# A change to a kernel

A Trainium2 kernel in raw Bass. Each change is traced through the code before it is run; then its result is given, and at the end why.

## The inputs

From the reference program:

~~~python
D_MODEL = 1024
BATCH = 1
SEQ = 256
DEPTH = 2
N_MIXERS = 2
N_POOL_LAYERS = (DEPTH + 1) // 2
N_ATTN_LAYERS = DEPTH // 2
POOL_WINDOWS = (2, 4, 8, 16)
POOL_GROUPS = len(POOL_WINDOWS)
POOL_CH = D_MODEL // POOL_GROUPS
ATTN_PATTERNS = ((128, 1), (512, 4), (2048, 16))
N_ATTN_GROUPS = len(ATTN_PATTERNS)
HEAD_DIM = 64
N_HEADS = D_MODEL // HEAD_DIM
Q_BLOCK = 128
N_EXPERTS = 64
TOP_K = 8
N_EXPERT_GROUPS = 8
TOPK_GROUPS = 4
D_EXPERT = 256
D_SHARED = 256
ROUTED_SCALE = 2.5
EXPERT_ROWS = 256
ALPHA = (2 * DEPTH) ** 0.25
BETA = (8 * DEPTH) ** -0.25
LN_EPS = 1e-5
kernel_name = "hybrid_pool_dilated_attn_moe_deepnorm"
F32 = jnp.float32
_drawn_inputs = setup_inputs
def setup_inputs(seed: int = 0) -> dict:
    key = jax.random.key(seed)
    ks = jax.random.split(key, 22)
    D = D_MODEL
    def nrm(k, shape, std):
        return jax.random.normal(k, shape, F32) * std
    return {
        "x": nrm(ks[0], (BATCH, SEQ, D), 1.0),
        "c": nrm(ks[1], (BATCH, D), 1.0),
        "ada_w": nrm(ks[2], (DEPTH, D, 6 * D), 0.2 * D ** -0.5),
        "ada_b": nrm(ks[3], (DEPTH, 6 * D), 0.02),
        "pool_w_in": nrm(ks[4], (N_POOL_LAYERS, D, D), D ** -0.5),
        "pool_w_grp": nrm(ks[5], (N_POOL_LAYERS, POOL_GROUPS, POOL_CH, POOL_CH), POOL_CH ** -0.5),
        "pool_scale": 1.0 + nrm(ks[6], (N_POOL_LAYERS, D), 0.1),
        "pool_w_out": nrm(ks[7], (N_POOL_LAYERS, D, D), BETA * D ** -0.5),
        "attn_w_in": nrm(ks[8], (N_ATTN_LAYERS, D, N_ATTN_GROUPS * 3 * D), D ** -0.5),
        "attn_w_out": nrm(ks[9], (N_ATTN_LAYERS, D, D), BETA * D ** -0.5),
        "ln1_g": 1.0 + nrm(ks[10], (DEPTH, D), 0.05),
        "ln1_b": nrm(ks[11], (DEPTH, D), 0.02),
        "router_w": nrm(ks[12], (DEPTH, D, N_EXPERTS), D ** -0.5),
        "router_b": nrm(ks[13], (DEPTH, N_EXPERTS), 0.01),
        "exp_w_gu": nrm(ks[14], (DEPTH, N_EXPERTS, D, 2 * D_EXPERT), D ** -0.5),
        "exp_w_down": nrm(ks[15], (DEPTH, N_EXPERTS, D_EXPERT, D), BETA * D_EXPERT ** -0.5),
        "sh_w_gu": nrm(ks[16], (DEPTH, D, 2 * D_SHARED), D ** -0.5),
        "sh_w_down": nrm(ks[17], (DEPTH, D_SHARED, D), BETA * D_SHARED ** -0.5),
        "ln2_g": 1.0 + nrm(ks[18], (DEPTH, D), 0.05),
        "ln2_b": nrm(ks[19], (DEPTH, D), 0.02),
    }
def setup_inputs(seed=0):
    import zlib
    import numpy as np
    out = dict(_drawn_inputs(seed))
    spreads = {}
    factors = {}
    for name, (base, spread) in spreads.items():
        noise = np.random.default_rng([zlib.crc32(name.encode()), seed]).standard_normal(out[name].shape)
        drawn = base * np.exp(spread * noise) if base else spread * noise
        out[name] = __import__('jax').numpy.asarray(drawn.astype(out[name].dtype))
    for name, factor in factors.items():
        out[name] = (out[name] * factor).astype(out[name].dtype)
    return out
~~~

## The kernel

This version passes the check below. Parts that the changes do not touch are left out, as marked.

~~~python
import math
from contextlib import ExitStack
import numpy as np
import concourse.bass as bass
from concourse import mybir
F32 = mybir.dt.float32
F32R = mybir.dt.float32r
BF16 = mybir.dt.bfloat16
I32 = mybir.dt.int32
ALU = mybir.AluOpType
ACT = mybir.ActivationFunctionType
AX = mybir.AxisListType
P = 128
D = 1024
KD = D // P
T = 256
TT = T // P
LAYERS = 2
MODS = 6
# ... lines 20 to 22 left out
NG = 3
DILATIONS = (1, 4, 16)
STEPS = (128, 128, 128)
HD = 64
HEADS = 16
HB = 4
BATCHES = HEADS // HB
BCOL = HB * HD
# ... lines 31 to 37 left out
SLOTS = 64
QUAD = 4
NQ = E // QUAD
OCT = 2 * QUAD
# ... lines 42 to 45 left out
HALF = 512
UNIT = 2048
UNITS = 12
# ... lines 49 to 52 left out
COL_COND, COL_POOL, COL_BIAS, COL_NORM = 0, 8, 16, 80
COL_WORDS = 128
ADA_SLICES = 2 * MODS * LAYERS
# ... lines 56 to 89 left out
        self.engine, self.sem, self.n = engine, sem, 0
# ... lines 91 to 96 left out
def build(nc, a, out):
    ctx = ExitStack()
    with ctx:
        def sb(name, shape, dt=F32):
            return ctx.enter_context(nc.sbuf_tensor(name, shape, dt))
        def sem(name):
            return ctx.enter_context(nc.semaphore(name))
# ... lines 104 to 109 left out
        hT = sb("h_transposed", [P, KD, T])
# ... lines 111 to 115 left out
        cols = sb("columns", [P, COL_WORDS])
        scale = sb("h_scale", [P, 4, KD])
# ... lines 118 to 149 left out
        PS = ctx.enter_context(nc.psum_tensor("psum", [P, 8, HALF], F32))
# ... lines 151 to 153 left out
        def phase(name, byte, shape, dt=F32):
            return nc.alloc_sbuf_tensor_at(name, shape, dt, offset=arena + 4 * UNITS * UNIT + byte)
        def in_route(name, n, shape, dt=F32):
            return nc.alloc_sbuf_tensor_at(name, shape, dt, offset=at_route + 4 * TT * E * n)
        selm = in_route("selection_masked", 0, [P, TT, E])
        lgT = in_route("logits_T", 0, [P, T])
# ... lines 160 to 164 left out
        def in_weights(name, unit, shape, dt=F32, byte=0):
            return nc.alloc_sbuf_tensor_at(name, shape, dt, offset=arena + 4 * UNIT * unit + byte)
        XgT = [slots0, phase("slots_of_tokens1", 0, [P, KD, OCT * SLOTS])]
        at_hT = arena + 4 * (UNITS * UNIT + 12288 + TT * D + 2 * D + KD * OCT * SLOTS)
        tmp = phase("residual_or_h", 0, [P, TT, D])
        hsh = phase("shared_hidden", 8192, [P, TT, HID])
        HTs = phase("shared_hidden_T", 10240, [P, KH, T])
# ... lines 172 to 178 left out
        PT = phase("slots_T", 44032, [P, T], F32R)
        Pm = [phase("slot_matrix0", 45056, [P, TT, OCT * SLOTS], F32R),
              nc.alloc_sbuf_tensor_at("slot_matrix1", [P, TT, OCT * SLOTS], F32R, offset=at_hT + 4096)]
        zT = phase("window_means_T", 0, [P, KD, T])
        u = phase("pool_in", 16384, [P, TT, D])
        y1T = phase("pool_mixed_T", 24576, [P, KD, T])
        more_sums = phase("more_modulation_sums", 8192, [P, 2, HALF])
        w_grp = phase("pool_group_weights", 32768, [P, 4, 2, 2 * P])
        bands = phase("pool_bands", 40960, [P, TT, 4, T])
        ada_late = phase("modulation_weights", 32768, [P, KD, HALF])
        qkv = phase("qkv", 0, [P, 2, NG, 3, HALF])
# ... lines 190 to 197 stand in the diff
            return W[:, u0 * UNIT:(u0 + n) * UNIT]
        ada_slice = [(0, s) for s in (SC1, SH1)] * 2 + [(0, G1)] * 2 + [(0, s) for s in (SC2, SH2)] * 2 + [(0, G2)] * 2
        ada_slice += [(1, s) for s in (SC1, SH1)] * 2 + [(1, G1)] * 2 + [(1, s) for s in (SC2, SH2)] * 2 + [(1, G2)] * 2
        ada_place = [0, 2, 4, 6, "S", 0, 2, 4, 6, "S", "X", "S", 0, 2, 4, 6] + ["S"] * 8
        def ada_half(n):
            return n % 2 if ada_slice[n][1] in (G1, G2) else n % 4 // 2
        def ada_w(n):
            at = ada_place[n]
            if at == "S":
                return slots0
            if at == "X":
                return ada_late
            return units(at, 2).rearrange("p (k n) -> p k n", k=KD)
# ... lines 211 to 217 stand in the diff
            return acc[:, n % 2, :] if n >= 16 or n % 4 < 2 else more_sums[:, n % 4 - 2, :]
        def sums_free(n):
            return max(16, n - 1) if n >= 16 else max(0, n - 3)
        def stage_of(n):
            L, kind = ada_slice[n]
            return 2 * L + (kind in (SC2, SH2))
        w_in = [units(8 + 2 * i, 2).rearrange("p (k n) -> p k n", k=KD // 2) for i in range(2)]
        w_out = units(8, 4).rearrange("p (k n) -> p k n", k=KD)
        def gu_w(s):
            return units(3 * s, 2).rearrange("p (k n) -> p k n", k=KD)
# ... lines 228 to 237 stand in the diff
        ada_mm, ada_copied, ada_acc = sem("ada_mm"), sem("ada_copied"), sem("ada_accumulated")
        sum_mm, sum_read, gate_in = sem("ada_sum_mm"), sem("ada_sum_read"), [sem(f"gate_bias_in{i}") for i in range(2)]
        dve_steps, pool_steps = sem("dve_steps"), sem("pool_steps")
        h_ready, h_act = sem("h_chunk_ready"), sem("h_chunk_ready_act")
# ... lines 242 to 248 left out
        y_ready = sem("mixer_or_experts_ready")
        y_read = sem("y_read")
# ... lines 251 to 255 left out
        logits_mm, sig_ready, mask_ready, rank_mm, sel_used = (sem(n) for n in ("logits_mm", "sig_ready", "mask_ready", "rank_mm", "sel_used"))
        waves_ready = sem("waves_ready")
        sh_gu, sh_silu, sh_h, sh_T, sh_HT, sh_dn = (sem(n) for n in ("sh_gu", "sh_silu", "sh_h", "sh_T", "sh_HT", "sh_dn"))
        shw_in = sem("shared_in")
# ... lines 260 to 266 stand in the diff
        out_done = sem("out_done")
        class Loop:
            def __init__(self, L):
                self.gu_in = [sem(f"gu_in{L}_{s}") for s in range(QUAD)]
# ... lines 271 to 292 left out
        def proj_of_head(h):
            hb, hh = h // HB, h % HB
            if hb >= BATCHES - 2:
                before, after = ([0, 1], [2]) if hh == 0 else ([3, 4], [5]) if hh == 1 else ([6, 7], [8])
                if h >= HEADS - HB - 1:
                    return [], []
            else:
                before, after = [([0], [1]), ([2], [3]), ([4], [5]), ([6, 7], [8])][hh]
            return [9 * (hb + 1) + j for j in before], [9 * (hb + 1) + j for j in after]
        def scores_late(h):
            return h % HB == HB - 1 and h // HB < BATCHES - 2
        def out_of_head(h):
            return {HEADS - 5: (0, 1), HEADS - 4: (2, 3), HEADS - 3: (4, 5), HEADS - 2: (6,)}.get(h, ())
        def place(h):
            return h // HB, h % HB // 2, h % 2
# ... lines 308 to 314 stand in the diff
            return ((0, 2), (2, 4), (0, 2), (0, 2))[m][t]
        def hT_chunk(m, t, k):
            return PS[:, hT_bank(m, t) + k // 4, k % 4 * P:(k % 4 + 1) * P]
        def u_bank(half, t):
# ... lines 319 to 325 left out
        def o_in(v, h):
            hb, pair, it = place(h)
            return in_order(v, 2 * hb + pair)[:, 2 * it:2 * it + 2]
# ... lines 329 to 334 left out
        def gain(engine, ops, step, n, tiles=range(TT)):
# ... lines 336 to 341 left out
            for t in tiles:
                engine.wait_ge(norm_ready, TT * n + t + 1)
                step(ops.tensor_tensor(x[:, t], x[:, t], lnp[:, 0], ALU.mult))
                step.settle()
                ops.tensor_tensor(x[:, t], x[:, t], lnp[:, 1], ALU.add).then_inc(x_ready[t], 1)
            for t in tiles:
                engine.wait_ge(x_ready[t], n + 1)
        def slice_lower(ops, n):
            ops.tensor_tensor(wr[n % 3][:, 1], slice_w(n), wr[n % 3][:, 0].bitcast(F32), ALU.subtract).then_inc(w_lo, 1)
        @block.sync
        def _(sp):
# ... lines 353 to 355 left out
            sp.dma_start(cols[:, :], a["cols"]).then_inc(cols_in, 16)
# ... lines 357 to 360 left out
            sp.dma_start(units(8, 2), a["pool_w_in"][0]).then_inc(win_in[0], 16)
            load_ada(2)
            load_ada(3)
            sp.dma_start(units(10, 2), a["pool_w_in"][1]).then_inc(win_in[1], 16)
# ... lines 365 to 367 left out
            sp.wait_ge(ada_mm, 1)
            load_ada(5)
            sp.wait_ge(ada_mm, 2)
            load_ada(6)
            sp.wait_ge(first_u, 1)
            sp.dma_start(units(8, 2), a["pool_w_out"][0]).then_inc(wout_in[0], 16)
            sp.wait_ge(ada_mm, 3)
            load_ada(7)
            sp.wait_ge(u_mm, 4)
            sp.dma_start(units(10, 2), a["pool_w_out"][1]).then_inc(wout_in[1], 16)
            sp.wait_ge(ada_mm, 4)
# ... lines 379 to 386 left out
            def experts(L):
# ... lines 388 to 394 left out
                for e in range(3):
                    if L == 0:
                        sp.wait_ge(ada_acc, (3, 4, 5)[e])
                        if e == 2:
                            sp.wait_ge(ada_acc, 6)
                            load_ada(11)
                            sp.wait_ge(y_ready, 2 * TT)
# ... lines 402 to 422 left out
                nw = sp.value_load(waves[0:1, 0:1], min_val=1, max_val=T // SLOTS)
# ... lines 424 to 427 left out
                return nw
            nw = experts(0)
            def load_slice(n):
                if n < 9 * BATCHES:
# ... lines 432 to 438 stand in the diff
            halves_before = sp.value_load(waves[0:1, 2:3], min_val=E - 2, max_val=T // SLOTS * E - 2)
            halves = sp.snap(nw * E)
            sp.wait_ge(loops[0].gu_mm, before_last)
            load_ada(12)
            sp.wait_ge(loops[0].dn_mm, halves_before)
            load_ada(13)
            load_ada(14)
            sp.wait_ge(loops[0].gu_mm, pairs)
            load_slice(0)
            load_ada(15)
# ... lines 449 to 457 stand in the diff
                if n in GEMV_LOADS:
                    m = 17 + GEMV_LOADS.index(n)
                    sp.wait_ge(ada_acc, m - 10)
                    load_ada(m)
                sp.wait_ge(w_lo, n - RAW + 1)
                load_slice(n)
            sp.wait_ge(w_lo, SLICES)
            sp.wait_ge(o_ready, HEADS)
            shared(1)
            sp.wait_ge(y_ready, 6 * TT)
# ... lines 468 to 473 left out
        def _(pool):
# ... lines 475 to 487 left out
            pool.wait_ge(ada_mm, 3)
# ... lines 489 to 493 left out
            def lower_h(L):
                pool.wait_ge(y_ready, 2 * TT * (2 * L + 1))
# ... lines 496 to 498 left out
            def shared_hidden(L):
                for t in range(TT):
                    pool.wait_ge(sh_silu, TT * L + t + 1)
                    G.tensor_tensor(hsh[:, t], hsh[:, t], sgs[:, t], ALU.mult).then_inc(sh_h, 1)
            def first_values(L):
                lo = loops[L]
                if L == 0:
                    pool.wait_ge(ada_mm, 5)
                else:
                    pool.wait_ge(y_ready, 6 * TT)
# ... lines 509 to 516 left out
            pool.wait_ge(y_read, 2 * TT)
# ... lines 518 to 520 left out
            pool.wait_ge(y_read, 4 * TT)
            load_gate(1, 1)
            pool.wait_ge(proj_copied, 1)
            gain(pool, G, step, 1)
            load_norm(2)
            pool.wait_ge(o_ready, HEADS)
# ... lines 527 to 535 left out
        def _(act):
            copy = nc.scalar.copy
            act.wait_ge(cols_in, 16)
            nc.scalar.activation(csil[:, :], cols[:, COL_COND:COL_COND + KD], ACT.Silu).then_inc(cond_ready, 1)
            def ada_copy(n):
                act.wait_ge(ada_mm, ON_PE.index(n) + 1)
# ... lines 542 to 544 left out
            def modulated(m, t, half, mms):
                act.wait_ge(hT_mm, mms)
                for k in range(4 * half, 4 * half + 4):
                    last = nc.scalar.activation(hT[:, k, t * P:(t + 1) * P], hT_chunk(m, t, k), ACT.Identity,
                                                bias=shiftc[:, m, k:k + 1], scale=scale[:, m, k:k + 1])
# ... lines 550 to 552 left out
            for half in range(2):
                act.wait_ge(sum_read, 2 * half + 2)
# ... lines 555 to 565 left out
            for k in range(KD):
                act.wait_ge(y1_mm, k // 2 + 1)
                nc.scalar.activation(y1T[:, k, :], PS[:, y1_bank(k // 2), (k % 2) * T:(k % 2 + 1) * T], ACT.Copy,
                                     scale=cols[:, COL_POOL + k:COL_POOL + k + 1]).then_inc(y1_act, 1)
            def load_sqrt():
                nc.scalar.activation(unused[:, :], cst[:, C_ONE:C_ONE + 1], ACT.Sqrt)
            def norm(n, tiles=range(TT)):
                for t in tiles:
# ... lines 574 to 576 left out
                    nc.scalar.activation(x[:, t, :], tmp[:, t, :], ACT.Identity, bias=shift[:, t:t + 1],
                                         scale=rstd[:, t:t + 1]).then_inc(norm_ready, 1)
            def moe(L):
                lo = loops[L]
                m = 2 * L + 1
                def slots_act(b, k, bank):
                    return nc.scalar.activation(XgT[b][:, k, :], PS[:, bank, :], ACT.Identity,
                                                bias=shiftc[:, m, k:k + 1], scale=scale[:, m, k:k + 1])
# ... lines 585 to 591 left out
                act.wait_ge(sum_read, (10, 24)[L])
# ... lines 593 to 600 left out
                nc.scalar.activation(score[:, :, :], PS[:, BGU, T:T + TT * E].rearrange("p (t e) -> p t e", t=TT), ACT.Sigmoid).then_inc(sig_ready, 1)
# ... lines 602 to 612 left out
                nw = act.value_load(waves[0:1, 0:1], min_val=1, max_val=T // SLOTS)
                with act.Fori(0, nw) as w:
                    with act.Fori(0, NO // 2) as g:
                        for i in range(8):
# ... lines 617 to 624 left out
                            for half in range(2):
                                act.wait_ge(lo.dn_mm, n * 2 + (half + 1))
                                nc.scalar.activation(yw[:, 0, half * HALF:(half + 1) * HALF], PS[:, BD + half, :], ACT.Copy,
                                                     scale=wslot[:, 0:1]).then_inc(lo.yh, 1)
            moe(0)
            def slice_high(n):
                if n < SLICES:
                    act.wait_ge(raw_in[n % RAW], 16 * (n // RAW + 1))
                    if n >= 3:
                        act.wait_ge(proj_mm, n - 2)
                    copy(wr[n % 3][:, 0], slice_w(n)).then_inc(w_hi, 1)
# ... lines 636 to 643 left out
            act.wait_ge(sum_read, 16)
            for t in range(TT):
                act.wait_ge(hT_mm, 8 + 2 * t + 1)
                for k in range(4):
                    last = nc.scalar.activation(tmp[:, t, k * P:(k + 1) * P], hT_chunk(2, t, k), ACT.Identity,
                                                bias=shiftc[:, 2, k:k + 1], scale=scale[:, 2, k:k + 1])
# ... lines 650 to 652 left out
                for half in range(2):
                    ks = slice(4 * half, 4 * half + 4)
                    copy(tokens_in(hThi, ks, t), tokens_out(t, ks)).then_inc(hT_act, 1)
            slice_high(1)
            slice_high(2)
# ... lines 658 to 665 stand in the diff
                slice_high(n + 3)
            def mixed_high(b):
                act.wait_ge(o_ready, HB * (b + 1))
                copy(hThi[:, 2 * b:2 * b + 2], mixedT[:, 2 * b:2 * b + 2]).then_inc(hT_act, 1)
            def softmax(h):
# ... lines 671 to 675 left out
                for j in range(2):
                    nc.scalar.activation(sp_[:, j], sp_[:, j], ACT.Copy, scale=zinv[:, j:j + 1]).then_inc(p_ready, 1)
            for n in range(9):
                projected(n)
            softmax(0)
            for h in range(HEADS):
                before, after = proj_of_head(h)
                for n in before:
                    projected(n)
                act.wait_ge(t_mm, h + 1)
                copy(pT[:, 0], PS[:, 2, :]).then_inc(pT_act, 1)
                if h < HEADS - 1 and not scores_late(h):
                    softmax(h + 1)
                for n in after:
                    projected(n)
                if scores_late(h):
                    softmax(h + 1)
                if h == HEADS - HB - 1:
                    mixed_high(BATCHES - 2)
                if h >= HEADS - HB:
                    act.wait_ge(o_mm, h + 1)
                    copy(o_in(hThi, h), o_out()).then_inc(hT_act, 1)
                if h == HEADS - HB:
# ... lines 699 to 703 left out
        def _(dve):
# ... lines 705 to 711 left out
            V.tensor_tensor(ident2[:, :], ident[:, 0:E], ident[:, E:P], ALU.add)
            V.memset(onesb, 1.0).then_inc(ident_ready, 1)
            def gemv(n, part=None):
                if part in (None, 0):
                    dve.wait_ge(*loaded(n))
                    dve.wait_ge(sum_mm, sums_free(n))
                for k in range(KD) if part is None else range(4 * part, 4 * part + 4):
                    if k == 0:
                        last = V.tensor_scalar(sums(n), ada_w(n)[:, 0, :], csil[:, 0:1], None, ALU.mult)
                    else:
                        last = V.scalar_tensor_tensor(sums(n), ada_w(n)[:, k, :], csil[:, k:k + 1], sums(n),
                                                      ALU.mult, ALU.add)
                    if k == KD - 1:
                        last.then_inc(ada_acc, 1)
                    else:
                        step(last)
                        step.settle()
            def ada_final(n):
                dve.wait_ge(sum_mm, n + 1)
                L, kind = ada_slice[n]
                half = ada_half(n)
                if kind in (G1, G2):
                    i = 0 if kind == G1 else 1
                    dve.wait_ge(gate_in[i], 16 * (L + 1))
                    g = gate[:, i, half * HALF:(half + 1) * HALF]
                    V.scalar_tensor_tensor(g, PS[:, sum_bank(n), :], 1.0, g, ALU.add, ALU.add).then_inc(sum_read, 1)
                    return
                m = stage_of(n)
                ks = slice(4 * half, 4 * half + 4)
                at = COL_BIAS + (2 * m + (kind in (SH1, SH2))) * KD + 4 * half
                bias = cols[:, at:at + 4]
                total = PS[:, sum_bank(n), 0:4]
                at = COL_NORM + 2 * (m - 1) * KD + 4 * half
                if m == 0:
                    if kind == SC1:
                        V.scalar_tensor_tensor(scale[:, 0, ks], total, 1.0, bias, ALU.add, ALU.add).then_inc(sum_read, 1)
                    else:
                        V.tensor_tensor(shiftc[:, 0, ks], total, bias, ALU.add).then_inc(sum_read, 1)
                elif kind in (SC1, SC2):
                    step(V.scalar_tensor_tensor(modc[:, :], total, 1.0, bias, ALU.add, ALU.add))
                    step.settle()
                    step(V.tensor_tensor(scale[:, m, ks], modc[:, :], cols[:, at:at + 4], ALU.mult))
                    V.tensor_tensor(shiftc[:, m, ks], modc[:, :], cols[:, at + KD:at + KD + 4], ALU.mult).then_inc(sum_read, 1)
                else:
                    dve.wait_ge(sum_read, n)
                    step(V.tensor_tensor(shiftc[:, m, ks], shiftc[:, m, ks], bias, ALU.add))
                    step.settle()
                    V.tensor_tensor(shiftc[:, m, ks], total, shiftc[:, m, ks], ALU.add).then_inc(sum_read, 1)
# ... lines 760 to 765 left out
            for half in range(2):
                for n in (2 * half, 2 * half + 1):
                    ada_final(n)
                dve.wait_ge(sum_read, 2 * half + 2)
# ... lines 770 to 778 left out
            def residual(n, t, b):
# ... lines 780 to 782 left out
                dve.wait_ge(y_ready, count)
                V.tensor_tensor(y, y, gate[:, n % 2, c], ALU.mult).then_inc(y_read, 1)
                dve.wait_ge(y_read, count)
# ... lines 786 to 788 left out
            def variance(n, t):
# ... lines 790 to 792 left out
                V.tensor_scalar(mv[:, t, 1:2], mv[:, t, 1:2], EPS, None, ALU.add).then_inc(var_ready, 1)
            def deviation(n, t):
# ... lines 795 to 797 left out
                V.scalar_tensor_tensor(shift[:, t:t + 1], mv[:, t, 0:1], -1.0, rstd[:, t:t + 1], ALU.mult, ALU.mult).then_inc(stat_ready, 1)
            def norm(n):
                dve.wait_ge(sum_read, (6, 12, 18, 24)[n])
# ... lines 801 to 820 left out
            def route(L):
                dve.wait_ge(rb_in, 16 * (L + 1))
                dve.wait_ge(sig_ready, L + 1)
                V.tensor_tensor(sel[:, :, :], score[:, :, :], bc_t(rb[:, :]), ALU.add).then_inc(sel_used, 1)
# ... lines 825 to 872 left out
                for t in range(TT):
                    step(V.tensor_scalar(sel[:, t], sel[:, t], wrec[:, t:t + 1], ROUTED_SCALE, ALU.mult, ALU.mult))
# ... lines 875 to 883 left out
                step(V.scalar_tensor_tensor(rank[:, :, 0:E], PS[:, BGU, 0:TT * E].rearrange("p (t e) -> p t e", t=TT), 1.0,
                                            mask[:, :, :], ALU.add, ALU.mult))
                step(V.tensor_reduce(most[:, :], PS[:, BGU, TT * E:(TT + 1) * E], AX.X, ALU.max))
                step.settle()
                step(V.tensor_scalar(rank[:, :, 0:E], rank[:, :, 0:E], -1.0, None, ALU.add))
                step(V.tensor_scalar(more[:, :], most[:, :], float(SLOTS), 1.0, ALU.is_gt, ALU.add))
                step.settle()
                step(V.tensor_scalar(rank[:, :, E:EPAD], rank[:, :, 0:EPAD - E], -float(SLOTS), None, ALU.add))
                step(V.scalar_tensor_tensor(more[:, :], most[:, :], 2.0 * SLOTS, more[:, :], ALU.is_gt, ALU.add))
                step.settle()
                step(V.scalar_tensor_tensor(more[:, :], most[:, :], 3.0 * SLOTS, more[:, :], ALU.is_gt, ALU.add))
                step.settle()
                V.tensor_scalar(waves[:, 1:2], more[:, :], float(E // 2), -1.0, ALU.mult, ALU.add)
                V.tensor_scalar(waves[:, 2:3], more[:, :], float(E), -2.0, ALU.mult, ALU.add)
# ... lines 898 to 905 left out
            def moe(L):
                lo = loops[L]
                m = 2 * L + 1
                def slots_dve(b, k, bank):
                    return V.tensor_scalar(XgT[b][:, k, :], PS[:, bank, :], scale[:, m, k:k + 1], shiftc[:, m, k:k + 1], ALU.mult, ALU.add)
                dve.wait_ge(sum_read, (10, 24)[L])
# ... lines 912 to 914 left out
                copy(lgT[:, :], PS[:, BGU, 0:T]).then_inc(logits_T, 1)
# ... lines 916 to 923 left out
                nw = dve.value_load(waves[0:1, 0:1], min_val=1, max_val=T // SLOTS)
                with dve.Fori(0, nw) as w:
                    with dve.Fori(0, NO // 2) as g:
                        for i in range(8):
                            n = (w * (NO // 2) + g) * 8 + i
                            dve.wait_ge(lo.silu, n + 1)
                            V.tensor_tensor(hx[:, :], sg[:, :], PS[:, BGU, HID:2 * HID], ALU.mult).then_inc(lo.h, 1)
                            dve.wait_ge(lo.tr, n + 1)
                            copy(PT[:, :].rearrange("p (t n) -> p t n", t=TT), slots_T()[:, :, 0:P])
                            for j in range(2):
                                s = slice(j * SLOTS, (j + 1) * SLOTS)
                                c = P + 2 * (2 * (i % 4) + j)
                                last = V.tensor_reduce(wslot[s, :], slots_T()[s, :, c:c + 2], AX.XY, ALU.add)
# ... lines 937 to 940 left out
                            for half in range(2):
                                dve.wait_ge(lo.yh, n * 2 + (half + 1))
                                c = slice(half * HALF, (half + 1) * HALF)
                                V.scalar_tensor_tensor(yw[:, 1, c], PS[:, BD + half, :], wslot[:, 0:1], yw[:, 0, c].bitcast(F32),
                                                       ALU.mult, ALU.subtract).then_inc(lo.yl, 1)
# ... lines 946 to 948 left out
                    V.tensor_scalar(rank[:, :, :], rank[:, :, :], -float(SLOTS), None, ALU.add).then_inc(lo.rank, 1)
# ... lines 950 to 953 left out
            def slice_low(n):
                if n < SLICES:
                    dve.wait_ge(w_hi, n + 1)
                    slice_lower(V, n)
            slice_low(0)
            for n in range(12, 16):
                ada_final(n)
            dve.wait_ge(sum_read, 16)
            for t in range(TT):
                dve.wait_ge(hT_mm, 8 + 2 * t + 2)
                for k in range(4, 8):
                    last = V.tensor_scalar(tmp[:, t, k * P:(k + 1) * P], hT_chunk(2, t, k), scale[:, 2, k:k + 1], shiftc[:, 2, k:k + 1],
                                           ALU.mult, ALU.add)
                last.then_inc(h_ready, 1)
                for half in range(2):
# ... lines 969 to 982 stand in the diff
                hb, pair, it = place(h)
                dve.wait_ge(s_mm, h + 1)
                for j in range(2):
                    for g, (c0, c1) in enumerate(((0, 256), (256, 384), (384, 512))):
                        last = V.scalar_tensor_tensor(PS[:, j, c0:c1], distT[:, it, c0:c1], -slope(g, hb * HB + 2 * pair + j),
                                                      PS[:, j, c0:c1], ALU.mult, ALU.add)
# ... lines 989 to 995 left out
            def mixed_low(b):
                dve.wait_ge(hT_act, 8 + b + 1)
                two = slice(2 * b, 2 * b + 2)
                V.tensor_tensor(hTlo[:, two], mixedT[:, two], hThi[:, two].bitcast(F32), ALU.subtract).then_inc(hT_dve, 1)
            head_scores(0)
            softmax_inverse(0)
# ... lines 1002 to 1011 stand in the diff
                    softmax_inverse(h + 1)
                for n in before:
# ... lines 1014 to 1021 stand in the diff
                else:
                    dve.wait_ge(hT_act, h)
                    V.tensor_tensor(o_in(hTlo, h), o_out(), o_in(hThi, h).bitcast(F32), ALU.subtract).then_inc(o_ready, 1)
# ... lines 1025 to 1027 left out
                if h == HEADS - HB - 2:
                    for b in range(BATCHES - 2):
                        mixed_low(b)
                if h == HEADS - HB - 1:
                    mixed_low(BATCHES - 2)
                if h == HEADS - HB:
                    slice_low(SLICES - 1)
                for n in after:
                    slice_low(n + 3)
                if gemv_of_head(h) is not None and h != HEADS - HB - 1:
                    gemv(*gemv_of_head(h))
# ... lines 1039 to 1043 left out
        def _(pe):
            mm = nc.tensor.matmul
            def ada(n):
                pe.wait_ge(*loaded(n))
                if bank_read(n):
                    pe.wait_ge(sum_read, bank_read(n))
                for k in range(KD):
                    cg = 32 * (k % 4)
                    last = mm(PS[cg:cg + 32, sum_bank(n), :], crep[:, k, :], ada_w(n)[:, k, :], start=k < 4, stop=k >= 4, tile_position=(0, cg))
                last.then_inc(ada_mm, 1)
            def ada_sum(n):
                on_pe = n in ON_PE
                if on_pe:
                    pe.wait_ge(ada_copied, ON_PE.index(n) + 1)
                else:
                    pe.wait_ge(ada_acc, ON_DVE.index(n) + 1)
                if bank_read(n):
                    pe.wait_ge(sum_read, bank_read(n))
                one = cst[:, C_SEL:C_SEL + 1] if on_pe else cst[:, C_ONE:C_ONE + 1]
                if ada_slice[n][1] in (G1, G2):
                    mm(PS[:, sum_bank(n), :], one.broadcast_to([P, P]), sums(n), start=True, stop=True).then_inc(sum_mm, 1)
                    return
                for k in range(4):
                    last = mm(PS[:, sum_bank(n), k:k + 1], sums(n)[:, k * P:(k + 1) * P], one, start=True, stop=True)
                last.then_inc(sum_mm, 1)
# ... lines 1069 to 1084 left out
            ada_sum(0)
            ada(1)
            ada_sum(1)
            def pool_u(half, t, part):
                for k in range(4 * part, 4 * part + 4):
                    last = mm(PS[:, u_bank(half, t), :], hT[:, k, t * P:(t + 1) * P], w_in[part][:, k - 4 * part, half * HALF:(half + 1) * HALF],
# ... lines 1091 to 1099 left out
            ada_sum(2)
            ada(3)
            pool_u(1, 1, 0).then_inc(first_u, 1)
            ada_sum(3)
# ... lines 1104 to 1110 left out
            for g in range(4):
                if g % 2 == 0:
                    pe.wait_ge(u_act, g + 2)
                for k in (2 * g, 2 * g + 1):
                    for t in range(TT):
                        last = mm(PS[:, z_bank(g), (k % 2) * T:(k % 2 + 1) * T], u[:, t, k * P:(k + 1) * P], bands[:, t, g, :],
# ... lines 1117 to 1127 left out
            for t in range(TT):
                for half in range(2):
# ... lines 1130 to 1135 left out
                    last.then_inc(y_ready, 1)
                for n in (6 + 2 * t, 7 + 2 * t):
                    ada_sum(n)
            def moe(L):
# ... lines 1140 to 1162 left out
                for t in range(TT):
# ... lines 1164 to 1166 left out
                    if t == 0:
# ... lines 1168 to 1172 left out
                        mm(PS[:, BGU, 2 * E:3 * E], onesb, maskb[:, 1], start=False, stop=True).then_inc(rank_mm, 1)
# ... lines 1174 to 1189 left out
                pe.wait_ge(sum_read, (12, 24)[L])
# ... lines 1191 to 1195 left out
                for k in range(KH):
                    for t in range(TT):
                        last = nc.tensor.transpose(PS[:, 2, k * T + t * P:k * T + (t + 1) * P], hsh[:, t, k::KH], ident)
                last.then_inc(sh_T, 1)
                pe.wait_ge(sh_HT, L + 1)
                for t in range(TT):
                    for half in range(2):
                        for k in range(KH):
                            last = mm(PS[:, 2 * t + half, :], HTs[:, k, t * P:(t + 1) * P], dn_w(3)[:, k, half * HALF:(half + 1) * HALF],
# ... lines 1205 to 1207 left out
                nw = pe.value_load(waves[0:1, 0:1], min_val=1, max_val=T // SLOTS)
                with pe.Fori(0, nw) as w:
                    with pe.Fori(0, NO // 2) as g:
                        it = w * (NO // 2) + g
                        for i in range(8):
                            n = it * 8 + i
                            ob, pair, ws = i // 4, i % 4, 2 * (i % 2)
                            slots = slice(pair * 2 * SLOTS, (pair + 1) * 2 * SLOTS)
# ... lines 1216 to 1221 left out
                            for k in range(KD):
                                for j in range(2):
                                    s0 = (2 * pair + j) * SLOTS
                                    last = mm(PS[j * SLOTS:(j + 1) * SLOTS, BGU, :], XgT[ob][:, k, s0:s0 + SLOTS], gu_w(ws + j)[:, k, :],
# ... lines 1226 to 1237 left out
                            for t in range(TT):
                                last = mm(slots_T()[:, t, 0:P + 2 * OCT], Pm[ob][:, t, slots], idw[:, ob, t, :],
# ... lines 1240 to 1246 left out
                            for half in range(2):
                                for k in range(KH):
                                    for j in range(2):
                                        last = mm(PS[j * SLOTS:(j + 1) * SLOTS, BD + half, :], HT[:, k, j * SLOTS:(j + 1) * SLOTS],
# ... lines 1251 to 1258 left out
                scatter(y_ready)
# ... lines 1260 to 1262 left out
            ada_sum(12)
            ada_sum(13)
            transpose_h(2, 0)
            ada_sum(14)
            ada_sum(15)
            transpose_h(2, 1)
            def three(out, parts, first, last):
                mm(out, *parts(0, 0), start=first, stop=False)
                mm(out, *parts(1, 0), start=False, stop=False)
                return mm(out, *parts(0, 1), start=False, stop=last)
            def project(n):
                j = n % 9
                if n >= 2:
                    pe.wait_ge(proj_copied, n - 1)
                if n == 0:
                    pe.wait_ge(sum_read, 16)
                    pe.wait_ge(hT_act, 7)
                    pe.wait_ge(hT_dve, 7)
                pe.wait_ge(w_lo, n + 1)
                w = wr[n % 3]
                for c in range(2):
                    for k in range(KD):
# ... lines 1285 to 1294 stand in the diff
                n = 9 * BATCHES + q
                pe.wait_ge(w_lo, n + 1)
                if c < 6:
                    pe.wait_ge(hT_act, 8 + q + 1)
                    pe.wait_ge(hT_dve, 8 + q + 1)
                else:
                    pe.wait_ge(o_ready, HEADS - HB + 2 * (c - 5))
                w = wr[n % 3][:, :, :, :].rearrange("p w k n -> p w (k n)").rearrange("p w (k n) -> p w k n", k=2)
                for t in range(TT):
                    for half in range(2):
                        def parts(ph, pw):
                            return (hThi, hTlo)[ph][:, c, t * P:(t + 1) * P], w[:, pw, k, half * HALF:(half + 1) * HALF]
                        last = three(PS[:, mixer_bank(2, t) + half, :], parts, c == 0, c == KD - 1)
                        if c == KD - 1:
                            last.then_inc(y_ready, 1)
                if k == 1 and c < KD - 1:
                    last.then_inc(proj_mm, 1)
            for n in range(9):
                project(n)
                if n in (4, 8):
                    ada_sum(16 + n // 8)
            def scores(h):
                hb, pair, it = place(h)
                if h % HB == 0:
                    pe.wait_ge(proj_copied, 9 * (hb + 1))
                if h:
                    pe.wait_ge(p_exp, 2 * h)
                own = slice(pair * T + it * P, pair * T + (it + 1) * P)
                for g in range(NG):
                    keys = slice(pair * T, (pair + 1) * T) if g == 0 else own
                    c0 = 0 if g == 0 else T + (g - 1) * P
                    for j in range(2):
                        r = slice(j * HD, (j + 1) * HD)
                        last = mm(PS[:, j, c0:c0 + keys.stop - keys.start], qkv[r, hb % 2, g, 0, own], qkv[r, hb % 2, g, 1, keys],
                                  start=True, stop=True, tile_position=(j * HD, 0))
                last.then_inc(s_mm, 1)
            scores(0)
            for h in range(HEADS):
                hb, pair, it = place(h)
# ... lines 1334 to 1350 stand in the diff
                        last = nc.tensor.transpose(PS[:, 2 + j, c * P:(c + 1) * P], sp_[:, j, c * P:(c + 1) * P], ident)
                last.then_inc(t_mm, 1)
                for n in after:
# ... lines 1354 to 1366 stand in the diff
                        v = qkv[:, hb % 2, (0, 0, 1, 2)[c], 2, col:col + HD]
                        last = mm(PS[j * HD:(j + 1) * HD, 2, 0:P], v, pT[:, j, c * P:(c + 1) * P], start=c == 0, stop=c == 3,
                                  tile_position=(0, j * HD))
                last.then_inc(o_mm, 1)
# ... lines 1371 to 1376 left out
def packed(v):
# ... lines 1378 to 1384 left out
    columns = np.arange(D).reshape(P, KD).T.reshape(-1)
# ... lines 1386 to 1390 left out
    cols = np.zeros((P, COL_WORDS), np.float32)
    cols[:, COL_COND:COL_COND + KD] = by_column(v["c"][0])
    cols[:, COL_POOL:COL_POOL + KD] = v["pool_scale"][0].reshape(KD, P).T
    for m in range(4):
        for i, s in enumerate(((1, 0), (4, 3))[m % 2]):
            at = COL_BIAS + (2 * m + i) * KD
            cols[:, at:at + KD] = by_column(v["ada_b"][m // 2][s * D:(s + 1) * D])
    for n, (g, b, L) in enumerate((("ln1_g", "ln1_b", 0), ("ln2_g", "ln2_b", 0), ("ln1_g", "ln1_b", 1))):
        for i, name in enumerate((g, b)):
            at = COL_NORM + (2 * n + i) * KD
            cols[:, at:at + KD] = by_column(v[name][L])
    v["cols"] = cols
# ... lines 1403 to 1405 left out
    v["attn_w_in"] = p_k(v["attn_w_in"][0], BCOL).reshape(9, BATCHES, P, KD * BCOL)
    v["attn_w_out"] = v["attn_w_out"][0].reshape(BATCHES, 2, P, D).transpose(0, 2, 1, 3).reshape(BATCHES, P, UNIT)
    v["bands"] = v["bands"].reshape(TT, P, 4, T).transpose(1, 0, 2, 3).reshape(P, UNIT)
    v["dist"] = v["dist"].reshape(TT, P, HALF).transpose(1, 0, 2).reshape(P, TT * HALF)
    return v
def kernel(**inputs):
# ... lines 1412 to 1421 left out
    out = nc.dram_tensor("out_x", (1, T, D), mybir.dt.float32, kind="ExternalOutput").ap()
# ... lines 1423 to 1425 left out
~~~

## The check

Each version is built for the chip and then run in the instruction-level simulator with its race detector on. The run must end, and the outputs must be finite and agree with the reference within bounds. A version can fail by a data race, a semaphore race, a deadlock, NaN or inf, wrong values, a read of memory that it has not written, or a refusal by the build. The simulator fills memory that was never written with NaN and refuses most reads of bytes that still belong to an earlier tile. The race detector takes semaphore waits and drains, with what follows from them, as order. Queue order serves between TensorE's matmuls and transposes, except in the row-tile case below; on another engine it does not order a compute instruction's write after an earlier compute instruction's read, whatever the distance. It also counts as data races, when nothing orders them, two engines on one PSUM bank and 32-partition quadrant, reads included; two matmuls from different row tiles of one tiling mode into one bank and quadrant; and two Pool instructions in which different Q7 cores both read or both write the same 16 partitions, the cores being counted from each operand's start partition. A wait on an engine's compute instruction covers its earlier compute instructions. Most reads of SBUF or PSUM bytes last written under another tensor's name are refused, padding included.

## Change 1, to the kernel above

~~~diff
--- before.py
+++ after.py
@@ -190,8 +190,9 @@
         sp_ = phase("scores", 36864, [P, TT, HALF])
         mixedT = phase("mixed_heads_T", 40960, [P, KD, T])
         wr = [in_weights(f"slice_parts{i}", u0, [P, 2, KD, BCOL], F32R) for i, u0 in enumerate((0, 2, 6))]
-        hTlo = in_weights("h_transposed_low", 4, [P, KD, T], F32R)
-        hThi = nc.alloc_sbuf_tensor_at("h_transposed_high", [P, KD, T], F32R, offset=at_hT)
+        hparts = in_weights("h_transposed_parts", 4, [P, 2, KD, T], F32R)
+        hThi, hTlo = hparts[:, 0], hparts[:, 1]
+        raw_extra = nc.alloc_sbuf_tensor_at("slice_raw", [P, KD, BCOL], F32, offset=at_hT)
         distT = in_weights("distances", 11, [P, TT, HALF])
         pT = in_weights("probabilities_T", 11, [P, TT, HALF], byte=4096)
         def units(u0, n):
@@ -211,7 +212,7 @@
         def loaded(n):
             return ada_in[ada_place[n]], 16 * ada_place[:n + 1].count(ada_place[n])
         def sum_bank(n):
-            return 3 if n == ADA_SLICES - 1 else 5 if n >= 16 else (6, 7, 4, 5)[n - 12] if n >= 12 else 6 + n % 2
+            return 3 if n >= 18 else n - 16 if n >= 16 else (6, 7, 4, 5)[n - 12] if n >= 12 else 6 + n % 2
         def bank_read(n):
             return n if n >= 16 else 0 if n < 2 else min(n - 1, 12)
         def sums(n):
@@ -228,10 +229,16 @@
         def dn_w(s):
             return units(3 * s + 2, 1).rearrange("p (k n) -> p k n", k=KH)
         RAW = 4
-        RAW_UNITS = (9, 10, 5, 8)
+        RAW_UNITS = (9, 10, None, 8)
         SLICES = 9 * BATCHES + 4
         def slice_w(n):
+            if RAW_UNITS[n % RAW] is None:
+                return raw_extra[:, :, :]
             return units(RAW_UNITS[n % RAW], 1).rearrange("p (k n) -> p k n", k=KD)
+        def proj_banks(n):
+            return slice(4 + 2 * (n % 2), 6 + 2 * (n % 2))
+        def is_query(n):
+            return n < 9 * BATCHES and n % 9 % 3 == 0
         x_in, cols_in, const_in = sem("x_in"), sem("cols_in"), sem("const_in")
         ident_ready, cond_ready = sem("ident_ready"), sem("cond_ready")
         ada_in = {u0: sem(f"ada_in{u0}") for u0 in (0, 2, 4, 6, "S", "X")}
@@ -260,7 +267,7 @@
         raw_in = [sem(f"slice_in{n}") for n in range(RAW)]
         w_hi, w_lo = sem("slice_high"), sem("slice_low")
         dist_in = sem("dist_in")
-        proj_mm, proj_copied = sem("proj_mm"), sem("proj_copied")
+        proj_mm, proj_high, proj_copied = sem("proj_mm"), sem("proj_high"), sem("proj_copied")
         s_mm, s_biased, max_ready, p_exp, t_mm = sem("s_mm"), sem("s_biased"), sem("max_ready"), sem("p_exp"), sem("p_T_mm")
         z_ready, p_ready = sem("softmax_inverse_ready"), sem("probabilities_ready")
         pT_act, pT_dve, o_mm, o_ready = sem("pT_act"), sem("pT_dve"), sem("o_mm"), sem("o_ready")
@@ -308,7 +315,7 @@
         def gemv_of_head(h):
             return (18 + h // 2, h % 2) if h < 12 else None
         def sum_of_head(h):
-            return 17 + h // 2 if h % 2 == 0 and 2 <= h <= 10 else None
+            return 17 + h // 2 if h % 2 == 0 and 2 <= h <= 10 else ADA_SLICES - 1 if h == HEADS - 2 else None
         def mixer_bank(n, t):
             return ((4, 0), (0, 2), (6, 4), (0, 2))[n][t]
         def hT_bank(m, t):
@@ -432,7 +439,7 @@
                     src = a["attn_w_in"][n % 9, n // 9]
                 else:
                     src = a["attn_w_out"][n - 9 * BATCHES]
-                sp.dma_start(units(RAW_UNITS[n % RAW], 1), src).then_inc(raw_in[n % RAW], 16)
+                sp.dma_start(slice_w(n), src.rearrange("p (k n) -> p k n", k=KD)).then_inc(raw_in[n % RAW], 16)
             GEMV_LOADS = (9, 13, 19, 24, 28, 33, 39)
             pairs = sp.snap(nw * (E // 2))
             before_last = sp.value_load(waves[0:1, 1:2], min_val=E // 2 - 1, max_val=T // SLOTS * (E // 2) - 1)
@@ -449,9 +456,9 @@
             load_slice(1)
             sp.wait_ge(loops[0].dn_mm, halves)
             load_slice(3)
-            sp.wait_ge(ada_mm, 9)
+            sp.wait_ge(y_ready, 4 * TT)
+            sp.wait_ge(y_read, 2 * TT + 1)
             load_slice(2)
-            sp.wait_ge(y_ready, 4 * TT)
             sp.dma_start(distT[:, :, :], a["dist"].rearrange("p (t n) -> p t n", t=TT)).then_inc(dist_in, 16)
             load_ada(16)
             for n in range(RAW, SLICES):
@@ -658,8 +665,8 @@
             def projected(n):
                 hb, j = n // 9, n % 9
                 act.wait_ge(proj_mm, n + 1)
-                nc.scalar.activation(qkv[:, hb % 2, j // 3, j % 3], PS[:, 6 + n % 2, :], ACT.Copy,
-                                     scale=HD ** -0.5 if j % 3 == 0 else 1.0).then_inc(proj_copied, 1)
+                nc.scalar.activation(qkv[:, hb % 2, j // 3, j % 3].rearrange("p (c t) -> p c t", c=2), PS[:, proj_banks(n), 0:T], ACT.Copy,
+                                     scale=HD ** -0.5 if is_query(n) else 1.0).then_inc(proj_high, 1)
                 if n == 9 * BATCHES - 1:
                     for b in range(BATCHES - 2):
                         mixed_high(b)
@@ -969,14 +976,23 @@
                     ks = slice(4 * half, 4 * half + 4)
                     dve.wait_ge(hT_act, 5 + 2 * t + half)
                     V.tensor_tensor(tokens_in(hTlo, ks, t), tokens_out(t, ks), tokens_in(hThi, ks, t).bitcast(F32), ALU.subtract).then_inc(hT_dve, 1)
-            for n in range(1, 12):
-                slice_low(n)
-                if n in (3, 4):
-                    gemv(16, n - 3)
-                if n == 7:
+            def projected(n):
+                hb, j = n // 9, n % 9
+                dve.wait_ge(proj_high, n + 1)
+                at = qkv[:, hb % 2, j // 3, j % 3].rearrange("p (c t) -> p c t", c=2)
+                V.scalar_tensor_tensor(at, PS[:, proj_banks(n), T:2 * T], HD ** -0.5 if is_query(n) else 1.0, at,
+                                       ALU.mult, ALU.add).then_inc(proj_copied, 1)
+            slice_low(1)
+            slice_low(2)
+            for n in range(9):
+                projected(n)
+                if n in (1, 2):
+                    gemv(16, n - 1)
+                if n == 5:
                     ada_final(16)
-                if n in (7, 8):
-                    gemv(17, n - 7)
+                if n in (5, 6):
+                    gemv(17, n - 5)
+                slice_low(n + 3)
             ada_final(17)
             dve.wait_ge(dist_in, 16)
             def head_scores(h):
@@ -1002,10 +1018,10 @@
             for h in range(HEADS):
                 before, after = proj_of_head(h)
                 early = h < HEADS - 1 and not scores_late(h)
+                for n in before:
+                    projected(n)
                 if early:
                     head_scores(h + 1)
-                if (n := sum_of_head(h)) is not None:
-                    ada_final(n)
                 dve.wait_ge(t_mm, h + 1)
                 copy(pT[:, 1], PS[:, 3, :]).then_inc(pT_dve, 1)
                 if early:
@@ -1014,8 +1030,10 @@
                     slice_low(n + 3)
                 if h == HEADS - HB - 1:
                     gemv(*gemv_of_head(h))
-                if h == HEADS - 2:
-                    ada_final(ADA_SLICES - 1)
+                for n in after:
+                    projected(n)
+                if (n := sum_of_head(h)) is not None:
+                    ada_final(n)
                 dve.wait_ge(o_mm, h + 1)
                 if h < HEADS - HB:
                     copy(o_in(mixedT, h), o_out()).then_inc(o_ready, 1)
@@ -1285,10 +1303,14 @@
                         if n == 0 and c == 0 and k == 4:
                             pe.wait_ge(hT_act, 8)
                             pe.wait_ge(hT_dve, 8)
-                        def parts(ph, pw):
-                            h, cols = (hThi, hTlo)[ph], slice(c * P, (c + 1) * P)
-                            return (w[:, pw, k, cols], h[:, k, :]) if j % 3 < 2 else (h[:, k, cols], w[:, pw, k, :])
-                        last = three(PS[:, 6 + n % 2, c * T:(c + 1) * T], parts, k == 0, k == KD - 1)
+                        cols = slice(c * P, (c + 1) * P)
+                        both = PS[:, proj_banks(n).start + c, :]
+                        if j % 3 < 2:
+                            mm(both, w[:, 0, k, cols], hparts[:, :, k, :], start=k == 0, stop=False)
+                            last = mm(both[:, 0:T], w[:, 1, k, cols], hThi[:, k, :], start=False, stop=k == KD - 1)
+                        else:
+                            mm(both, hThi[:, k, cols], w[:, :, k, :], start=k == 0, stop=False)
+                            last = mm(both[:, 0:T], hTlo[:, k, cols], w[:, 0, k, :], start=False, stop=k == KD - 1)
                 last.then_inc(proj_mm, 1)
             def out_project(c):
                 q, k = c // 2, c % 2
@@ -1334,17 +1356,14 @@
                 before, after = proj_of_head(h)
                 for n in before:
                     project(n)
-                n = sum_of_head(h)
-                if n is not None:
-                    ada_sum(n)
                 if h < HEADS - 1 and not scores_late(h):
                     scores(h + 1)
                 if h:
                     pe.wait_ge(pT_act, h)
                     pe.wait_ge(pT_dve, h)
                     pe.wait_ge(o_ready, h)
-                if h == HEADS - 1:
-                    pe.wait_ge(sum_read, ADA_SLICES)
+                    if sum_of_head(h - 1) is not None:
+                        pe.wait_ge(sum_read, sum_of_head(h - 1) + 1)
                 for j in range(2):
                     pe.wait_ge(p_ready, 2 * h + j + 1)
                     for c in range(4):
@@ -1354,13 +1373,12 @@
                     project(n)
                 for c in out_of_head(h):
                     if c == 0:
-                        pe.wait_ge(sum_read, ADA_SLICES - 1)
                         pe.wait_ge(proj_copied, 9 * BATCHES)
                     out_project(c)
                 pe.wait_ge(pT_act, h + 1)
                 pe.wait_ge(pT_dve, h + 1)
-                if h == HEADS - 2:
-                    ada_sum(ADA_SLICES - 1)
+                if sum_of_head(h) is not None:
+                    ada_sum(sum_of_head(h))
                 for c in range(4):
                     for j in range(2):
                         col = (0, 1, it, it)[c] * BCOL + (2 * pair + j) * HD
~~~

### Trace

1. Hunks in order.
- hThi and hTlo become halves of `hparts` (units 4-5). `raw_extra` takes the bytes at `at_hT`.
- `sum_bank`: 16 goes to bank 0, 17 to bank 1, 18 and later to bank 3.
- Raw slot 2 becomes `raw_extra`. `proj_banks` gives banks 4,5 or 6,7.
- New semaphore `proj_high`. `sum_of_head(14)` = 23.
- `load_slice` goes through `slice_w`. Slice 2 loads after `y_ready` 8 and `y_read` 5.
- ACT `projected` writes the first half and increments `proj_high`. DVE gains `projected`, which adds the second half and increments `proj_copied`.
- The DVE prologue and head loop are reordered.
- PE `project` issues two matmuls per k instead of three.
- PE head loop: `ada_sum` moves behind the pT waits, and the `sum_read` waits change.

2. Space and names. `hparts` is 2*8*256 = 4096 words, two units, 4 and 5. `wr` takes 0-1, 2-3 and 6-7; raw slots take 9, 10, 8. Nothing overlaps. Units 4-5 held `ada_w(14)`. ACT waits `sum_read` 16 before writing hThi, DVE likewise before hTlo, and sum 14 follows all reads of that weight. In layer 1, `sp.wait_ge(y_ready, 6 * TT)` covers PE's last read of hparts before expert loads.

3. `raw_extra` is 8192 bytes at `at_hT`, the size hThi had there; `slot_matrix1` covers the upper 4096 bytes. Does the slice 2 DMA meet late use? `y_ready` 8 covers PE's scatter and everything before it. `y_read` 5 is the first residual of moe(0), covering DVE's earlier instructions. Some writers of the slot matrices are in lines left out, so any Pool part stays open. Both waits depend on nothing that needs slice 2, so there is no cycle.

4. Arithmetic of `project`. For j%3<2, `mm(both, w[:, 0, k, cols], hparts[:, :, k, :])` streams 2*256 = 512 columns: 0:256 gets w_hi·h_hi and 256:512 gets w_hi·h_lo. The second matmul adds w_lo·h_hi into 0:256. With `start=k == 0` only on the first, the bank's bits are cleared once and later writes add. For values, 0:256 gets h_hi·w_hi + h_lo·w_hi and 256:512 gets h_hi·w_lo. ACT writes scale times the first half, and DVE adds scale times the second half. All three products are present, with the old layout. Output is one bank of 512 fp32, and both operands are F32R. The output is written as 512 flat and the moving operand as 2x256; element counts agree. `stop` is never set on 256:512; the Trainium skill's PSUM page says `last_mm` has no observable effect on hardware.

5. DVE's new instruction has one PSUM input and `at` in SBUF, so it is legal. `dve.wait_ge(proj_high, n + 1)` orders it after ACT on both bytes and banks. PE reuses banks at n+2 behind `pe.wait_ge(proj_copied, n - 1)`: project(2) waits 1, project(20) waits 19, project(35) waits 34, each meaning DVE finished n-2. First use of 4-7 follows `sum_read` 16, which covers sums 12-15 in 6,7,4,5.

6. Prologue progress on DVE. Slices 0-2 are lowered, then projected(0), slice_low(3), projected(1), gemv(16,0), slice_low(4), projected(2), gemv(16,1), slice_low(5). PE project(3) needs `w_lo` 4, available after projected(0). Sync at n=9 needs gemv(16) complete and then issues weight 17; gemv(17,0) at n=5 waits for it. `load_slice(8)`, already issued, needs only `w_lo` 5. No cycle.

7. Where do sums 16 and 17 land now? PE runs `ada_sum(16)` after project(4) into bank 0 and `ada_sum(17)` after project(8) into bank 1. Earlier hT transposes in banks 0-3 were read before `hT_act` 8 and `hT_dve` 8, which project(0) waits for. Sum 17 also waits `sum_read` 17. The writes themselves are ordered.

8. Who reads them, and what overwrites them? Next on PE is `scores(0)`. It waits `proj_copied` 9; the `p_exp` wait sits under `if h:` and does not run. It then writes `PS[:, j, c0:...]` for j=0 and 1: banks 0 and 1, all 128 partitions.
 - Sum 16: DVE reads bank 0 in `ada_final(16)` at n=5, before projected(8), so `proj_copied` 9 covers that read.
 - Sum 17: DVE order is projected(8), which raises `proj_copied` to 9, then `slice_low(11)`, then `ada_final(17)`, which reads `PS[:, 1, :]` as a gate slice of 512 columns.

 The increment that releases `scores(0)` precedes the read. Nothing after `ada_sum(17)` on PE waits for `sum_read` 18 before `scores(0)`; the printed text from the project loop through `scores(0)` is contiguous. DVE's `dve.wait_ge(sum_mm, 18)` orders the read after the sum, not before the scores. So PE's scores write to bank 1 and DVE's read are unordered: same bytes, same bank and quadrants. Bank 5 had no such neighbour.

9. Could the first DVE score work hide this? `head_scores(0)` follows `ada_final(17)` on DVE, but PE waits for it only at later heads. The next PE wait on `sum_read`, at `ada_sum(18)` in head 2, is too late. With `slice_low(11)` standing between, the scores can easily overwrite the gate sum too.

10. Remaining head loop. `ada_sum(18)` at h=2 follows `pT_act` 3 and `pT_dve` 3, so bank 3 is free; head 3's transposes wait `sum_read` 19. The same pattern holds at h=10 (22, wait 23) and h=14 (23, wait 24). DVE's `ada_final` comes before its `o_mm` wait while PE's `ada_sum` comes before PV, so no cycle. At h=3, project(17) needs projected(15), done in DVE's before part. At h=10, project(35) needs projected(33), likewise. Mixed hThi writes follow `proj_mm` 36.

11. Weighing. The missing order in step 8 holds on every schedule, since no semaphore path leads from the read of sum 17 to `scores(0)`. The risks in step 3 and in the 2x256 operand shape are only possible. The race detector is expected to report PE's write against DVE's read in PSUM bank 1, before any numerical comparison.

Verdict before the run: it fails with a data race (chance of passing: 4 in 100).

### Result

The version failed with a data race.

~~~text
PsumBankConflict: PSUM bank conflict (core 0): DVE READ(psum) and the earlier PE WRITE(psum) both use PSUM bank 1, partitions 0-31, and nothing orders them: the earlier instruction is PE instruction #2063 and engine DVE is only synchronized with PE instructions through #2057.
Prior Instruction I-4701 :  PE Matmult out=[dt.float32@psum_set+896:[[4096, 128], [1, 128]]] in=[dt.float32@qkv_77_set+593408:[[9216, 64], [1, 128]], dt.float32@qkv_77_set+592896:[[9216, 64], [1, 128]]] start_tensor_calc=True stop_tensor_calc=True tile_size=(64, 128) tile_position=(64, 0)  update:S[s_mm]++1
Current Instruction I-2395 : DVE TensorScalarPtr wait:S[gate_bias_in0]>=32 out=[dt.float32@gates_set+512:[[2048, 128], [1, 512]]] in=[dt.float32@psum_set+512:[[4096, 128], [1, 512]], 1, dt.float32@gates_set+512:[[2048, 128], [1, 512]]] op0=AluOpType.add reverse0=False op1=AluOpType.add reverse1=False apply_transpose=False is_tensor_scalar_addr=False is_scalar_tensor_tensor=True is_tensor_tensor_scan=False negate_second_output=False  update:S[ada_sum_read]++1
~~~

## Trying a fix

Step 8 found this fault. The message's PE write at 896 is `scores(0)`, j=1, column 384 of bank 1; its DVE read at 512, gated by `gate_bias_in0` 32, is `ada_final(17)`. PE needs `sum_read` 18 before those scores. Sum 16 and the bank 3 sums already have such cover.

~~~diff
--- before.py
+++ after.py
@@ -1351,4 +1351,5 @@
                                   start=True, stop=True, tile_position=(j * HD, 0))
                 last.then_inc(s_mm, 1)
+            pe.wait_ge(sum_read, 18)
             scores(0)
             for h in range(HEADS):
~~~

The eighteenth `sum_read` increment is `ada_final(17)`, so the scores now follow the read of bank 1. On DVE that read needs `w_hi` 12, `sum_mm` 18 and the gate bias; the printed waits behind these need no score, so no cycle appears. Later sums raise the count only after this wait. What remains is a fault hidden further on, in the head loop or in `raw_extra`; the printed orders there look sound. Chance of passing: 87 in 100.

The patched version passed the check.

The run confirms that the wait for `sum_read` 18 closes the reported conflict; the version was not run on a chip. It cures the fault and keeps every line of the change. It gives up an overlap: all of `scores(0)`, its bank 0 matmuls included, now follows `slice_low(11)` and `ada_final(17)`. The pass shows no second fault. The load of the gate bias stands in left-out lines, so that it needs no score rests on the pass.

## Why change 1 failed

The deciding rule is the Trainium skill's PSUM page: accesses by two engines to one bank and quadrant must be ordered. A wait on an engine's increment does not cover what that engine does after it. Before the change sum 17 sat in bank 5, which `scores` does not write. A chip would be harmed: the scores can overwrite the gate sum before it is read, and an overlap raises `PSUM_COLLISION`.

The trace in hindsight. Step 8 decided it: it placed `projected(8)`, which releases `scores(0)`, ahead of `ada_final(17)`, and found no wait for `sum_read` 18 between `ada_sum(17)` and `scores(0)` on PE. Step 9 rightly put the next PE wait on `sum_read` at `ada_sum(18)` in head 2.

One clause of step 9 is false: PE does not wait for `head_scores(0)` only at later heads. The `p_ready` waits before head 0's own transposes already depend on it. They too come after `scores(0)`, so the conclusion stands.

Step 3 left any Pool part behind `raw_extra` open because some writers of the slot matrices are in lines left out. Its layout and step 4's 512-column matmul with a 2x256 moving operand stand unchanged in the patched version, so the check accepts both. The bank reuse of step 5 and the progress arguments of steps 6 and 10 are likewise borne out by that pass in the simulator.

To carry over. When a PSUM result moves to another bank, find the neighbouring accesses by any engine to that bank and quadrant, and what orders them. For a later write, check that its release comes after the other engine's read, not merely after an earlier instruction of that engine.
